# A change to a kernel

A Trainium2 kernel in Tile. Each change is traced through the code before it is run; then its result is given, and at the end why.

## The inputs

From the reference program:

~~~python
D_MODEL = 1024
BATCH = 1
SEQ = 512
DEPTH = 2
CHUNK = 64
N_META = 16
N_HEADS_A = 8
HEAD_DIM = 64
D_A = N_HEADS_A * HEAD_DIM
N_IDX_HEADS = 8
IDX_DIM = HEAD_DIM
TOPK_MAX = 256
POOL_WINDOWS = (2, 4, 8, 16)
N_POOL_GROUPS = len(POOL_WINDOWS)
D_B = D_MODEL // 2
POOL_GROUP_DIM = D_B // N_POOL_GROUPS
Q_BLOCK = 128
ROPE_THETA = 10000.0
EPS = 1e-6
NEG_INF = -1e30
IN_WIDTHS = (D_A, HEAD_DIM, HEAD_DIM, D_A, D_B, D_B, N_IDX_HEADS * IDX_DIM, IDX_DIM, N_IDX_HEADS, 2 * D_MODEL)
D_IN = sum(IN_WIDTHS)
kernel_name = 'hybrid_dsa_pool_gated_block'
_drawn_inputs = setup_inputs
def setup_inputs(seed: int = 0) -> dict:
    key = jax.random.key(seed)
    ks = jax.random.split(key, 12)
    def nrm(k, shape, scale):
        return scale * jax.random.normal(k, shape, jnp.float32)
    return {
        'x': nrm(ks[0], (BATCH, SEQ, D_MODEL), 1.0),
        'meta_tokens': nrm(ks[1], (N_META, D_MODEL), 1.0),
        'norm_gain': 1.0 + nrm(ks[2], (DEPTH, D_MODEL), 0.05),
        'w_in': nrm(ks[3], (DEPTH, D_MODEL, D_IN), D_MODEL ** -0.5),
        'q_norm_gain': 1.0 + nrm(ks[4], (DEPTH, HEAD_DIM), 0.05),
        'k_norm_gain': 1.0 + nrm(ks[5], (DEPTH, HEAD_DIM), 0.05),
        'pool_w': nrm(ks[6], (DEPTH, N_POOL_GROUPS, POOL_GROUP_DIM, POOL_GROUP_DIM), POOL_GROUP_DIM ** -0.5),
        'pool_b': nrm(ks[7], (DEPTH, D_B), 0.02),
        'pool_scale': 1.0 + nrm(ks[8], (DEPTH, D_B), 0.1),
        'w_branch_a': nrm(ks[9], (DEPTH, D_A, D_MODEL), D_A ** -0.5),
        'w_branch_b': nrm(ks[10], (DEPTH, D_B, D_MODEL), D_B ** -0.5),
        'w_out': nrm(ks[11], (DEPTH, D_MODEL, D_MODEL), D_MODEL ** -0.5),
    }
def setup_inputs(seed=0):
    import zlib
    import numpy as np
    out = dict(_drawn_inputs(seed))
    spreads = {}
    factors = {'q_norm_gain': 8.0, 'k_norm_gain': 8.0, 'pool_b': 6.016}
    for name, (base, spread) in spreads.items():
        noise = np.random.default_rng([zlib.crc32(name.encode()), seed]).standard_normal(out[name].shape)
        drawn = base * np.exp(spread * noise) if base else spread * noise
        out[name] = jnp.asarray(drawn.astype(out[name].dtype))
    for name, factor in factors.items():
        out[name] = (out[name] * factor).astype(out[name].dtype)
    return out
~~~

## The kernel

This version passes the check below. Parts that the changes do not touch are left out, as marked.

~~~python
from collections import deque
from contextlib import ExitStack, nullcontext
import concourse.bass as bass
import concourse.tile as tile
from concourse import mybir
from concourse._compat import with_exitstack
F32 = mybir.dt.float32
F32R = mybir.dt.float32r
AF = mybir.ActivationFunctionType
OP = mybir.AluOpType
AX = mybir.AxisListType
D = 1024
KT = D // 128
T = 528
NM = 16
NH = 8
HD = 64
EPS = 1e-6
BIG = 1e30
TAKEN = -3e38
IDX_SCALE = (NH ** -0.5) * (HD ** -0.5)
TOK = [(0, 16), (16, 128), (144, 128), (272, 128), (400, 128)]
HB = 272
# ... lines 24 to 30 stand in the diff
W1 = 4
LAG0 = 2
LAG2 = 3
FI = 6
QN = 2
R_IDX = 3
UF = 2
QI = 3
LEAD = 5
MIXED = 10
NK = [144, 272, 400, 528]
KPARTS = [[(0, 144)], [(0, 272)], [(0, 400)], [(0, 272), (272, 256)]]
KV = 200
class Metered:
    def __init__(self, engine, cost):
        self.engine, self.cost, self.us = engine, cost, 0.0
    def __getattr__(self, name):
        fn = getattr(self.engine, name)
        def call(*a, **k):
            self.us += self.cost(name, *a)
            return fn(*a, **k)
        return call
def cols(ap):
    n = 1
    for d in ap.shape[1:]:
        n *= d
    return n
def pe_cost(name, out, a, b):
    if name == "transpose":
        return 0.082 if a.dtype == F32R else 0.107
    n = cols(b)
    if a.dtype == F32R:
        return max(n / 2167, 0.107)
    return 4 * n / 2400 / (2 if out.shape[0] <= 64 else 1)
def dve_cost(name, out, a=None, *rest):
    if name == "memset":
        return 0.1
    n = max(cols(out), cols(a))
    return 0.15 + n * (0.00052 if name in ("tensor_copy", "tensor_scalar") else 0.00104)
@with_exitstack
def tile_block(ctx: ExitStack, tc: tile.TileContext, x, meta, w_in, pool_w, w_a, w_b, w_out, rows, hgain, c_tab, out):
    nc = tc.nc
    act, gp = nc.scalar, nc.gpsimd
    pe, dve = Metered(nc.tensor, pe_cost), Metered(nc.vector, dve_cost)
    one = ctx.enter_context(tc.tile_pool(name="one", bufs=1))
    wpool = ctx.enter_context(tc.tile_pool(name="wpool", bufs=2))
    tmp = ctx.enter_context(tc.tile_pool(name="tmp", bufs=2))
    psum = ctx.enter_context(tc.tile_pool(name="psum", bufs=4, space=bass.MemoryType.PSUM))
    ctx.enter_context(tc.manual_schedule(engines={mybir.EngineType.PE, mybir.EngineType.DVE}))
    def f(ap):
        return ap.bitcast(F32)
    BANKS = {"d": 3, "a": 4, "v": 1}
    def bank(tag, dt=F32):
        return psum.tile([128, 512], dt, tag=tag, name=tag, bufs=BANKS[tag])
    def w_rows(w, c0, cols):
# ... lines 86 to 92 stand in the diff
        chunks.append([(wi[:, :, 2176:2432], 0)])
# ... lines 94 to 100 stand in the diff
        first_mixed.add(len(chunks))
        mixed |= set(range(len(chunks), len(chunks) + MIXED))
        chunks += [[(wi[:, :, c:c + 256], 0)] for c in (640, 896, *mb, 2760, 3016, 3272, 3528)]
        chunks += [[(w_rows(w_a[l], c, 512), 0)] for c in (0, 512)]
        chunks += [[(w_rows(w_out[l], c, 256), 0)] for c in (0, 256, 512, 768)]
    W = {"load": 0, "prep": 0, "use": 0}
    raws, ready = {}, {}
    def w_place():
        c = W["load"]
        W["load"] += 1
        kt = chunks[c][0][0].shape[1]
        raws[c] = [wpool.tile([128, kt // 2, 2048 // kt], F32, tag="raw", name="raw", bufs=4) for s in range(2)]
        return c
    def w_fetch(c, s):
        kt = chunks[c][0][0].shape[1]
        if c in mixed:
            src, _ = chunks[c][0]
            for e in range(2):
                nc.sync.dma_start(quarters(c)[s][:, e], src[:, 4 * s:4 * s + 4, 128 * e:128 * e + 128])
            return
        for src, o in chunks[c]:
            nc.sync.dma_start(raws[c][s][:, :, o:o + src.shape[2]], src[:, s * kt // 2:(s + 1) * kt // 2, :])
# ... lines 123 to 129 stand in the diff
            for s in range(2):
                w_fetch(c, s)
    prep_q = deque()
    hold = [10 ** 6]
    popped = [0]
    progress = {}
    def prep_one():
        popped[0] += 1
        prep_q.popleft()()
    def w_tile():
        return wpool.tile([128, 1024], F32R, tag="w", name="w", bufs=8)
    def w_prep_enqueue(casts_first=False, after=None):
        c = W["prep"]
        if c >= len(chunks):
            return
        W["prep"] += 1
        kt = chunks[c][0][0].shape[1]
        cols = 2048 // kt
        if c in plain:
            return
        ready[c] = {}
        if c in mixed:
            prep_q.extend(mixed_prep(c))
            return
        parts = ready[c] = ([], [])
        def split(which):
            t = w_tile().rearrange("p (k e) -> p k e", e=cols)
            parts[which].extend(t[:, k] for k in range(kt // 2))
            return t
        his = {}
        def high(s):
            his[s] = split(0)
            act.copy(his[s], raws[c][s])
        def low(s):
            dve.tensor_sub(split(1), raws[c][s], f(his[s]))
            if s == 1 and c not in keep:
                del raws[c]
                w_load()
        def second():
            low(0)
            high(1)
        def minus(s):
            t = split(1)
            act.activation(t, raws[c][s], AF.Copy, scale=-1.0)
            gp.dma_start(t, raws[c][s], accum_op=OP.add)
        def plus(s):
            t = split(0)
            act.copy(t, raws[c][s])
            if s == 1:
                del raws[c]
                w_load()
        def highs():
            with tc.issue_after(after) if after else nullcontext():
                high(0)
                high(1)
        if casts_first:
            prep_q.extend((highs, lambda: low(0), lambda: low(1)))
        elif c in by_dma:
            prep_q.extend((lambda: minus(0), lambda: minus(1), lambda: plus(0)))
            if c in metas:
                prep_q.append(lambda: meta_queries(metas[c], raws[c]))
            prep_q.append(lambda: plus(1))
        else:
            prep_q.extend((lambda: high(0), second, lambda: low(1)))
    def mixed_prep(c):
        r0, r1 = quarters(c)
        blk = {"a11": r0[:, 0], "a21": r0[:, 1], "a12": r1[:, 0], "a22": r1[:, 1]}
        src = {"a11": "a11", "a12": "a12", "a22": "a22", "s3": "a11", "s2": "s2", "s1": "a21", "s4": "a12"}
        ops = ready[c]
        def hi(n):
            t = w_tile().rearrange("p (s k e) -> p s k e", s=2, k=4)
            ops[n] = t
            act.copy(t[:, 0], blk[src[n]])
        def lo(n):
            dve.tensor_sub(ops[n][:, 1], blk[src[n]], f(ops[n][:, 0]))
        def mix(eng, to, x, y, op):
            eng.tensor_tensor(blk[to], blk[x], blk[y], op=op)
        def i0():
            if c in first_mixed:
                sum_by_dma(blk["a21"], blk["a22"])
            hi("a11")
        def i1():
            lo("a11")
            hi("a12")
        def i2():
            lo("a12")
            blk["s2"] = tmp.tile([128, 544], F32, tag="L", name="s2", bufs=LB)[:, :512].rearrange(
                "p (k e) -> p k e", k=4)
            mix(dve, "s2", "a11", "a21", OP.add)
            sum_by_dma(blk["a12"], blk["s2"])
            mix(dve, "a11", "s2", "a22", OP.subtract)
        def i3():
            hi("s2")
        def i4():
            lo("s2")
            if c + 1 in mixed:
                r0, r1 = quarters(c + 1)
                sum_by_dma(r0[:, 1], r1[:, 1])
            hi("s1")
        def i5():
            lo("s1")
# ... lines 231 to 241 stand in the diff
        def counted(fn):
            def item():
                fn()
                progress[c] += 1
            return item
        progress[c] = 0
        return [counted(fn) for fn in (i0, i1, i2, i3, i4, i5, i6, i7, i8)]
    def flush_prep():
        while prep_q:
            prep_one()
    def chunk(ahead=True):
        flush_prep()
        c = W["use"]
        W["use"] += 1
        if ahead:
            w_prep_enqueue()
        return ready.pop(c)
    pend = deque()
    fill = deque()
    count = [0]
    rate = [1]
    def later(fn, n=2):
        pend.append((count[0] + n, fn))
    def pump(n=1):
        for _ in range(n):
            while fill:
                try:
                    next(fill[0])
                    break
                except StopIteration:
                    fill.popleft()
    credit = [0.0]
    sel = deque()
    spare, seen = [0.0], [0.0, 0.0]
    def half_done():
        credit[0] += rate[0] / 2
        n = int(credit[0])
        credit[0] -= n
        pump(n)
    def group_done():
        count[0] += 1
        due = [p for p in pend if p[0] <= count[0]]
        for p in due:
            pend.remove(p)
        for p in due:
            p[1]()
        if prep_q and hold[0]:
            hold[0] -= 1
            prep_one()
        half_done()
# ... lines 292 to 294 left out
        while spare[0] > 0 and sel:
            before = dve.us
            try:
                next(sel[0])
            except StopIteration:
                sel.popleft()
            spare[0] -= dve.us - before
        seen[1] = dve.us
    def flush():
        while pend:
            pend.popleft()[1]()
    def drain():
        while fill:
# ... lines 308 to 380 left out
    def tables(l, keys):
        if keys:
            gk = tmp.tile([128, 64], F32, tag="gk", name="gk", bufs=1)
            gp.tensor_scalar(gk, gains[:, 1, l], -0.125, None, op0=OP.mult)
# ... lines 385 to 389 left out
        s4 = stab.rearrange("p t (a d) -> p t a d", a=2)
        gp.tensor_tensor(Cg, ctab, bc(g), op=OP.mult)
        gp.tensor_tensor(Sg.rearrange("p t (a d) -> p t a d", a=2), s4, sw(g), op=OP.mult)
    def inv_rms(o, i, eng=gp):
        half = mhalf[:o.shape[0], :1].to_broadcast(list(o.shape))
        if i is not None:
            eng.tensor_scalar(o, i, EPS, None, op0=OP.add)
        return gp.tensor_tensor(o, o, half, op=OP.pow).ins
    hhi = one.tile([128, KT, T], F32R, name="hhi")
    hlo = one.tile([128, KT, T], F32R, name="hlo")
    H = hhi, hlo
    NF = [None]
    NM = []
# ... lines 403 to 414 left out
    def norm_half(l, hf, rstd, lag=1, pool=(1, 3, 5, 7), done=False):
        a, n = (0, HB) if hf == 0 else (HB, T - HB)
        column = (lambda k: None) if done else norm_cols(l, rstd, (0, 1, 2) if hf == 0 else (3, 4))
        nf = [NF[0][k // 4][:, k % 4, a:a + n] for k in range(KT)]
        for k in range(KT + lag):
# ... lines 420 to 422 left out
            if k >= lag:
                j = k - lag
                (gp if j in pool else dve).tensor_sub(hlo[:, j, a:a + n], nf[j], f(hhi[:, j, a:a + n]))
# ... lines 426 to 432 left out
    def meta_sum(ps, n, then):
        part = tmp.tile([128, HB], F32, tag="tt", name="part", bufs=6)
        act.copy(part[:, :n], ps[:, :n])
        def add():
# ... lines 437 to 439 left out
        later(add, 1)
    def meta_queries(g, raw):
# ... lines 442 to 444 left out
        later(lambda: meta_sum(ps, 256, lambda total: q_post(0, total, True, dst, g)), 1)
# ... lines 446 to 490 left out
    def kv_post(l, t, ps):
# ... lines 492 to 497 left out
        if l == 0:
            act.activation(ss[:m], ss[:m], AF.Relu, bias=e0[:m, t:t + 1])
            gp.tensor_tensor(rk0[:m, t:t + 1], ss[:m], mhalf[:m], op=OP.pow)
# ... lines 501 to 513 left out
        if t:
            act.activation(V[:, t - 1, :], ps[:, 64:128], AF.Copy, scale=half)
            if t == 1:
                act.activation(X0["w"], ps[:, 192:200], AF.Copy, scale=plain_)
                later(late_weights, 1)
# ... lines 519 to 521 left out
        else:
# ... lines 523 to 528 left out
            later(meta_values, 3)
        gp.tensor_tensor(t1[:m, :128], t1[:m, :128], t2[:m, :128], op=OP.add)
# ... lines 531 to 548 left out
        later(second, 1)
        later(third, 2)
        later(trans, 4)
    def q_post(t, ps, normed, dst, g=0):
# ... lines 553 to 562 left out
            sq = tmp.tile([128, HB], F32, tag="tt", name="sq", bufs=6)
            act.activation(sq[:m, :256], ps[:m, :256], AF.Square, scale=HD ** -0.5)
            ss = small(4, "ss4")
            rq = small(4, "rq")
        def norms():
            dve.tensor_reduce(ss[:m], sq[:m, :256].rearrange("p (h d) -> p h d", h=4), axis=AX.X, op=OP.add)
            inv_rms(rq[:m] if t == 0 else RQ[:, t - 1, 4 * g:4 * g + 4], ss[:m], dve)
        if normed and t == 0:
            norms()
        gp.tensor_tensor(t1[:m, :256], t1[:m, :256], t2[:m, :256], op=OP.add)
        if normed:
            qs = tmp.tile([128, 544], F32R, tag="L", name="qs", bufs=LB)[:, :512].rearrange("p (h c) -> p h c", h=4)
        else:
            qs = tmp.tile([128, 4, 128], F32R, tag="P", name="qs", bufs=PB)
        def second():
            if normed and t == 0:
                dve.tensor_tensor(v1, v1, rq[:m, :, None].to_broadcast([m, 4, 64]), op=OP.mult)
            act.copy(qs[:m, :, 0:64], v1)
            if normed and t:
                norms()
        def third():
            dve.tensor_sub(qs[:m, :, 64:128], v1, f(qs[:m, :, 0:64]))
        def trans():
            tp = bank("a", F32R)
            for h in range(4):
                pe.transpose(tp[:, h * 128:h * 128 + m], qs[:m, h, :], identr[:m, :m])
            act.copy(dst, f(tp).rearrange("p (h c) -> p h c", h=4)[:, :, :m])
        later(second, 1)
        later(third, QN if normed else QI)
        later(trans, QN + 1 if normed else QI + 1)
    SC = {}
    def index_steps(i, g, qS):
        n = NK[i]
        for hh in range(4):
            h = 4 * g + hh
            r = tmp.tile([128, 544], F32, tag="L", name="r", bufs=LB)
            for o, w in KPARTS[i]:
                ps = bank("a")
                pe.matmul(ps[:, :w], qS[:, hh, :], KI[0][:, 0, o:o + w], start=True, stop=False)
                pe.matmul(ps[:, :w], qS[:, hh, :], KI[0][:, 1, o:o + w], start=False, stop=True)
                e = min(w, n - o)
                act.activation(r[:, o:o + e], ps[:, :e], AF.Relu, scale=wab[:, i - 1, h:h + 1])
            later(lambda h=h, r=r: accumulate(i, h, r), 1)
            yield
    def accumulate(i, h, r):
        n = NK[i]
        if h == 0:
            SC[i] = tmp.tile([128, n], F32, tag=f"sc{i}", name=f"sc{i}", bufs=1)
            dve.tensor_scalar(SC[i], r[:, :n], wsg[:, i - 1, 0:1], 0.0, op0=OP.mult, op1=OP.add)
        else:
# ... lines 613 to 620 stand in the diff
        w4 = X0["w"].rearrange("p (g a b) -> p a g b", g=2, a=2)
        for a in range(2):
            pe.matmul(wp[64 * a:64 * a + 64, :4].rearrange("p (g b) -> p g b", g=2), ident[:, 64:128], w4[:, a],
                      start=True, stop=True)
        act.activation(X0["abs"], wp[:, :4], AF.Abs, scale=IDX_SCALE)
        act.activation(X0["sign"], wp[:, :4], AF.Sign, scale=-1.0)
    def late_queries(g, raw, now):
        ps = bank("d")
        for k in range(KT):
            for a in range(2):
                pe.matmul(ps[64 * a:64 * a + 64, :128], NF[0][k // 4][:, k % 4, 80:144],
                          raw[k // 4][:, k % 4, 128 * a:128 * a + 128], start=k == 0, stop=k == KT - 1,
                          skip_group_check=True)
        def post():
            p3 = ps[:, :128].rearrange("p (h d) -> p h d", h=2)
            t1 = tmp.tile([128, HB], F32, tag="tt", name="t1", bufs=6)
            t2 = tmp.tile([128, HB], F32, tag="tt", name="t2", bufs=6)
            v1 = t1[:, :128].rearrange("p (h d) -> p h d", h=2)
            dve.tensor_tensor(v1, p3, ctab0[:, None, :].to_broadcast([128, 2, 64]), op=OP.mult)
            dve.tensor_tensor(t2[:, :128].rearrange("p (h a d) -> p h a d", h=2, a=2), swapped(ps[:, :128], 2),
                              stab0.rearrange("p (a d) -> p a d", a=2)[:, None, :, :].to_broadcast([128, 2, 2, 32]),
                              op=OP.mult)
            gp.tensor_tensor(t1[:, :128], t1[:, :128], t2[:, :128], op=OP.add)
            qs = tmp.tile([128, 2, 128], F32R, tag="P", name="qs", bufs=PB)
            dst = tmp.tile([128, 2, 128], F32R, tag="B", name="q0", bufs=8)
            def trans():
                tp = bank("a", F32R)
                for b in range(2):
                    pe.transpose(tp[:, b * 128:b * 128 + 128], qs[:, b, :], identr)
                act.copy(dst, f(tp)[:, :256].rearrange("p (h c) -> p h c", h=2))
            later(lambda: act.copy(qs[:, :, 0:64], v1), 1)
            later(lambda: dve.tensor_sub(qs[:, :, 64:128], v1, f(qs[:, :, 0:64])), QI)
            later(trans, QI + 1)
            later(lambda: fill.append(late_scores(g, dst)), FI - 1)
        if now:
            post()
        else:
            later(post, 1)
    def late_scores(g, q):
        n = NK[0]
        for b in range(2):
            r = tmp.tile([128, 544], F32, tag="L", name="r", bufs=LB)
            ps = bank("a")
            pe.matmul(ps[:, :n], q[:, b, :], KI[0][:, 0, :n], start=True, stop=False)
            pe.matmul(ps[:, :n], q[:, b, :], KI[0][:, 1, :n], start=False, stop=True)
            e = 2 * g + b
            act.activation(r[:, n - 1::-1], ps[:, :n], AF.Relu, scale=X0["abs"][:, e:e + 1])
            later(lambda e=e, r=r: late_sum(e, r), 1)
            yield
    def late_sum(e, r):
        n = NK[0]
        if e == 0:
            SC[0] = tmp.tile([128, n], F32, tag="sc0", name="sc0", bufs=1)
            dve.tensor_scalar(SC[0], r[:, :n], X0["sign"][:, 0:1], 0.0, op0=OP.mult, op1=OP.add)
        else:
            dve.scalar_tensor_tensor(SC[0], r[:, :n], X0["sign"][:, e:e + 1], SC[0], op0=OP.mult, op1=OP.add)
        if e == 3:
            later(late_fold, 1)
# ... lines 679 to 686 left out
    def topk_steps(tiles):
        for rnd in range(16):
            now = [i for i in tiles if i or rnd < 2]
            m8 = {}
            for i in now:
                m8[i] = small(8, "m8")
                dve.max(m8[i], SC[i])
            yield
            for i in now:
                dve.match_replace(SC[i], m8[i], SC[i], TAKEN)
            yield
        for i in tiles:
            dve.tensor_scalar(SC[i], SC[i], TAKEN, BIG, op0=OP.not_equal if i else OP.is_equal, op1=OP.mult)
            if i == 0:
                dve.memset(SC[0][0:64, 0:64], BIG)
        yield
# ... lines 703 to 705 left out
    def attention(ensure):
        st, pvs, pms, turned = {}, {}, {}, []
        def logits(u):
# ... lines 709 to 714 left out
            for hh in range(2):
                h = 2 * j + hh
                qS = QS[i, h // 4][:, h % 4, :]
                for pi, (o, w) in enumerate(KPARTS[i]):
# ... lines 719 to 721 left out
                    st[u].append((hh, pi, o, w, ps))
        def soft(u):
# ... lines 724 to 726 left out
            L = {}
            for hh, pi, o, w, ps in st[u]:
# ... lines 729 to 731 left out
                dve.tensor_tensor_reduce(L[hh][:, o:o + e], ps[:, :e], SC[i][:, n - 1::-1] if i == 0 else SC[i][:, o:o + e], 1.0,
                                         3e38 if pi == 0 else mn[:, hh:hh + 1], op0=OP.add, op1=OP.min,
# ... lines 734 to 740 left out
        def scale(u):
# ... lines 742 to 746 left out
            for hh in range(2):
                act.activation(L[hh][:, 16:n], L[hh][:, 16:n], AF.Copy, scale=rs[:, hh:hh + 1])
                (gp if j < 3 else dve).tensor_scalar(pms[i][:, 2 * j + hh, :], L[hh][:, 0:16], rs[:, hh:hh + 1], None, op0=OP.mult)
            st[u] = L
        def turn(u):
            i = u // 4
            L = st[u]
            pts = []
            for b0 in range(1, i + 2, 2):
# ... lines 756 to 763 left out
                pts.append((bs, pt))
# ... lines 765 to 784 left out
        def gated(i):
# ... lines 786 to 788 left out
            split_q.append((s, 128))
        for u in range(-1, 17):
# ... lines 791 to 797 left out
            if u >= 1:
                turned.append(u - 1)
                if u % 4 == 0 or (u > 8 and u % 2 == 0):
                    while turned:
# ... lines 802 to 805 left out
            if u >= 1 and u % 4 == 0:
                while SIL["made"] < 8:
# ... lines 808 to 814 left out
    def meta_attn(qm):
# ... lines 816 to 840 left out
        split_q.append((0, 16))
        yield
    def sums_of_h(l, s0, n2):
        ts_ = one.tile([128, 2, 2, 4, T // 2], F32R, tag="R", name="hsum")
        c0, c1 = slice(s0, s0 + n2), slice(s0 + n2, s0 + 2 * n2)
        far = dram.tile([128, 2, 2, 2, n2], F32, name=f"far{l}")
        nf = NF[0]
        t1_ = []
        def sums(g):
            k = slice(2 * g, 2 * g + 2)
            a0, a1, b0, b1 = nf[0][:, k, c0], nf[0][:, k, c1], nf[1][:, k, c0], nf[1][:, k, c1]
            dve.tensor_tensor(a0, a0, a1, op=OP.subtract)
            dve.tensor_tensor(a1, b1, a1, op=OP.subtract)
            dve.tensor_tensor(b1, b1, a0, op=OP.add)
            dma(far[:, 0, g], a0)
            act.copy(ts_[:, 1, 0, k, :n2], a1)
            act.activation(ts_[:, 0, 0, k, :n2], b1, AF.Copy, scale=-1.0)
        def lows(g):
            k = slice(2 * g, 2 * g + 2)
            a1, b0, b1 = nf[0][:, k, c1], nf[1][:, k, c0], nf[1][:, k, c1]
            dve.tensor_tensor(b0, b1, b0, op=OP.subtract)
            dma(far[:, 1, g], b0)
            dve.tensor_sub(ts_[:, 1, 1, k, :n2], a1, f(ts_[:, 1, 0, k, :n2]))
            dve.scalar_tensor_tensor(ts_[:, 0, 1, k, :n2], b1, -1.0, f(ts_[:, 0, 0, k, :n2]), op0=OP.mult,
                                     op1=OP.subtract)
        back = {}
        def fetch(w, g):
            k = slice(2 * g, 2 * g + 2)
            t = SIL["a"][:, k, :n2] if w == 0 else sheet(T, "hsheet")[:, :2 * n2].rearrange("p (k c) -> p k c", k=2)
            back[w, g] = [(k, t)]
            for k, t in back[w, g]:
                dma(t, far[:, w, g, k.start - 2 * g:k.stop - 2 * g])
        def high(w, g):
            if w == 0 and not t1_:
                t1_.append(one.tile([128, 2, 4, T // 2], F32R, tag="Alo", name="hsum1"))
            for k, t in back[w, g]:
                act.copy(H[0][:, k, c1] if w else t1_[0][:, 0, k, :n2], t)
        def low(w, g):
            for k, t in back.pop((w, g)):
                hi, lo = [H[s][:, k, c1] if w else t1_[0][:, s, k, :n2] for s in range(2)]
                dve.tensor_sub(lo, t, f(hi))
        early = deque([lambda: sums(0), lambda: lows(0), lambda: sums(1), lambda: lows(1)])
        late = deque([lambda: fetch(1, 0), lambda: fetch(1, 1), lambda: high(1, 0), lambda: low(1, 0),
                      lambda: high(1, 1), lambda: low(1, 1), lambda: fetch(0, 0), lambda: fetch(0, 1)])
        def last_sum():
            for g in range(2):
                high(0, g)
            for g in range(2):
                low(0, g)
        operands = {
            "a11": lambda s, k: H[s][:, k, c0],
            "a12": lambda s, k: H[s][:, 4 + k, c0],
            "s4": lambda s, k: H[s][:, 4 + k, c1],
            "s1": lambda s, k: t1_[0][:, s, k, :n2],
            "s2": lambda s, k: ts_[:, 0, s, k, :n2],
            "s3": lambda s, k: ts_[:, 1, s, k, :n2],
            "a22": lambda s, k: H[s][:, k, c1],
# ... lines 898 to 905 stand in the diff
            c = W["use"]
            W["use"] += 1
            ops = ready[c]
            w_prep_enqueue()
            bs = [bank("d") for _ in range(3)]
            U, S, X = (bs[r] for r in ROLES[q % 3])
            done = [0]
            def product(ps, name, start):
                while progress[c] <= NEEDS[name]:
                    prep_one()
                B, wt = operands[name], ops[name]
                for k in range(4):
                    for e, (x, y) in enumerate(((0, 0), (0, 1), (1, 0))):
                        pe.matmul(ps[:, :n2], wt[:, x, k], B(y, k), start=start and k == e == 0,
# ... lines 920 to 925 stand in the diff
                    prep_one()
            def gate(eh, t, src, in_sheet):
                j = 2 * g + eh
                cs = slice(s0 + t * n2, s0 + (t + 1) * n2)
                sign = -1.0 if eh else 1.0
                if g < 0:
                    d = sa[:, 2 * q + eh, cs]
                    act.activation(d, src, AF.Tanh, scale=0.5)
                    def product_():
                        dve.scalar_tensor_tensor(d, d, sign, src, op0=OP.add, op1=OP.mult)
                        SIL["made"] += 1
                    later(product_, 2)
                elif g < 4:
                    th = src if in_sheet else sheet(n2, "th")[:, :n2]
                    act.activation(th, src, AF.Tanh, scale=0.5 * sign)
                    d = zb[:, j, cs]
                    later(lambda: dve.scalar_tensor_tensor(d, th, 1.0, d, op0=OP.add, op1=OP.mult), 2)
                else:
                    act.activation(ta[j - KT][:, cs], src, AF.Tanh, scale=0.5 * sign)
            def total(eh, t, ps, part):
                o = sheet(n2, "c")[:, :n2]
                dve.tensor_tensor(o, ps[:, :n2], part, op=OP.add)
                gate(eh, t, o, True)
            def out(ps, name):
                o = sheet(n2, name)[:, :n2]
                act.copy(o, ps[:, :n2])
                return o
            if g >= 4:
                for j in (2 * g - KT, 2 * g + 1 - KT):
                    ta[j] = tmp.tile([128, T], F32, tag="B", name="ta", bufs=8)
            product(U, "a11", True)
            p1 = out(U, "p1")
            end()
            product(X, "a12", True)
            end()
            product(U, "s2", False)
            u = out(U, "u2")
            total(0, 0, X, p1)
            end()
            product(S, "s1", True)
            p5 = out(S, "p5")
            end()
            if q == MIXED - 1:
                alos()
            product(U, "s3", False)
            total(1, 1, U, p5)
            end()
            product(S, "s4", False)
            end()
            product(U, "a22", False)
            total(0, 1, S, u)
            gate(1, 0, U[:, :n2], False)
            end()
            splits()
# ... lines 980 to 995 left out
    def x_roots(tiles):
# ... lines 997 to 1002 left out
        with tc.issue_after(inv_rms(rstd[:, c], ss0[:, c])):
            gp.tensor_scalar(e0[:, c], ss0[:, c], EPS, EPS * EPS, op0=OP.mult, op1=OP.add)
# ... lines 1005 to 1016 left out
    def first_keys():
# ... lines 1018 to 1036 left out
        dve.tensor_reduce(fold, ident.rearrange("p (j c) -> p c j", j=4), axis=AX.X, op=OP.add)
# ... lines 1038 to 1050 left out
        for b in range(2):
            NM.append(tmp.tile([128, 4, 32], F32, tag="pm", name="nm"))
# ... lines 1053 to 1056 left out
    def x_group(t):
        ps = bank("d")
        x_mm(ps, t, range(KT))
        later(lambda: kv_post(0, t, ps), 2)
# ... lines 1061 to 1063 left out
    for l in range(2):
# ... lines 1065 to 1068 left out
        def turn_rows(k):
# ... lines 1070 to 1076 left out
            later(leave, 1)
        rate[0] = R_IDX
        def index_queries(t, g, w):
            qi = tmp.tile([128, 4, 128], F32R, tag="B", name="qi", bufs=8)
            ps = tok_group(t, w)
            later(lambda: q_post(t, ps, False, qi), 1)
            later(lambda: fill.append(index_steps(t - 1, g, qi)), FI)
# ... lines 1084 to 1091 left out
        for t in (1, 2):
            later(lambda t=t, ps=pss[t]: kv_post(l, t, ps), 1)
        later(lambda ps=pss[0]: meta_sum(ps, KV, lambda total: kv_post(l, 0, total)), 1)
# ... lines 1095 to 1099 left out
        if l == 0:
# ... lines 1101 to 1119 left out
            order = ("q", 3), ("q", 4)
        else:
# ... lines 1122 to 1124 left out
            order = ("q", 2), ("k", 3), ("k", 4), ("q", 3), ("q", 4)
        for what, t in order:
            if what == "k":
                ps = plain_group(t, raws[kv])
                later(lambda t=t, ps=ps: kv_post(l, t, ps), 1)
# ... lines 1130 to 1145 left out
                dma(kept[:, k, :], RES[0][:, k, :])
            group_done()
        s0, n2 = (0, T // 2) if l == 0 else (16, (T - 16) // 2)
        early, late, last_sum, operands = sums_of_h(l, s0, n2)
        def queries(g):
            w = chunk()
            for t in range(1, 5):
                dst = QS[t - 1, g] = tmp.tile([128, 4, 128], F32R, tag="B", name="qq", bufs=8)
                ps = tok_group(t, w)
                later(lambda t=t, ps=ps, dst=dst: q_post(t, ps, True, dst, g), 1)
                group_done()
        tables(l, False)
        sb = one.tile([128, 4, T], F32, tag="D", name="silb")
        for c in range(2):
            w = chunk()
            for mi in range(2):
                j = 2 * c + mi
                for hf, a, n, o in halves:
                    ps = dense(w, mi, a, n)
                    th = sheet(n, "th")
                    act.activation(th[:, :n], ps[:, :n], AF.Tanh, scale=0.5)
                    later(lambda th=th, ps=ps, j=j, a=a, n=n: dve.scalar_tensor_tensor(
                        sb[:, j, a:a + n], th[:, :n], 1.0, ps[:, :n], op0=OP.add, op1=OP.mult), 1)
                    group_done()
                    if hf and early:
                        early.popleft()()
        pw = tmp.tile([128, 4, 128], F32, tag="B", name="pw", bufs=8)
        nc.sync.dma_start(pw, pool_w[l].rearrange("g c d -> c g d"))
        mhi = one.tile([128, 4, T], F32R, tag="Ahi", name="mhi")
        mlo = one.tile([128, 4, T], F32R, tag="Alo", name="mlo")
        def finish(j, u, cur):
            dve.scalar_tensor_tensor(cur[:, 16:544], cur[:, 16:544], 1.0 / (2 << j), u[:, 16:544], op0=OP.mult,
                                     op1=OP.subtract)
        def mix(j, u, pj, l=l, pw=pw, sb=sb, mhi=mhi, mlo=mlo, halves=halves):
            b = parT[:, 16 + 4 * l + j:17 + 4 * l + j]
            s = psc[:, 4 * l + j:4 * l + j + 1]
            pss = []
            for hf, a, n, o in halves:
                ps = bank("a")
                pe.matmul(ps[:, :n], pw[:, j, :], pj[:, 16 + a:16 + a + n], start=True, stop=True)
                pss.append(ps)
            def second():
                for (hf, a, n, o), ps in zip(halves, pss):
                    d = sb[:, j, a:a + n]
                    dve.scalar_tensor_tensor(d, ps[:, :n], b, d, op0=OP.add, op1=OP.mult)
                    act.activation(mhi[:, j, a:a + n], d, AF.Copy, scale=s)
            def third():
                for hf, a, n, o in halves:
                    dve.scalar_tensor_tensor(mlo[:, j, a:a + n], sb[:, j, a:a + n], s, f(mhi[:, j, a:a + n]),
                                             op0=OP.mult, op1=OP.subtract)
# ... lines 1196 to 1201 stand in the diff
                j = 2 * c + mi
                u = tmp.tile([128, 544], F32, tag="L", name="u", bufs=LB)
                gp.memset(u[:, 0:16], 0.0)
                for hf, a, n, o in full:
                    ps = dense(w, mi, a, n)
                    act.copy(u[:, 16 + a:16 + a + n], ps[:, :n])
                    group_done()
                cur, other = u, None
                for e in range(j + 1):
                    d = 1 << e
                    lo_ = 2 * d - 1
                    nxt = other if other is not None else tmp.tile([128, 544], F32, tag="L", name="us", bufs=LB)
                    gp.tensor_tensor(nxt[:, lo_:544], cur[:, lo_:544], cur[:, lo_ - d:544 - d], op=OP.add)
# ... lines 1215 to 1231 stand in the diff
                        sel.popleft()
            yield from attention(ensure)
            if l == 0:
                yield from meta_attn(qm)
        for _ in range(2):
            late.popleft()()
        late.appendleft(lambda: None)
        for c in range(2):
            w = chunk()
            if c == 1:
# ... lines 1242 to 1250 stand in the diff
                    if late and (l == 1 or hf):
                        late.popleft()()
                    group_done() if hf else half_done()
        hold[0] = 10 ** 6
        last_sum()
        ahi = one.tile([128, 4, T], F32R, tag="Ahi", name="ahi")
        alo = one.tile([128, 4, T], F32R, tag="Alo", name="alo")
        alo_q = []
        def splits():
            while split_q:
                a, n = split_q.pop(0)
                act.copy(ahi[:, :, a:a + n], sa[:, :, a:a + n])
                alo_q.append((a, n))
        def alos(keep=0):
# ... lines 1265 to 1271 stand in the diff
        flush()
        for c in range(2):
            w = chunk()
            for mi in range(4):
                j = 4 * c + mi
                for hf, a, n, o in (halves if l == 0 else [(0, 16, HB - 16, 0), (1, HB, T - HB, 0)]):
                    ps = dense(w, mi, a, n, (ahi, alo), 4, True)
                    d = ta[j][:, a:a + n]
                    dve.scalar_tensor_tensor(d, d, 1.0, ps[:, :n], op0=OP.add, op1=OP.mult)
                    dve.tensor_add(d, d, zb[:, j, a:a + n])
                    act.copy(hhi[:, j, a:a + n], d)
                    if j < KT - 1:
                        pool_end = gp.tensor_sub(hlo[:, j, a:a + n], d, f(hhi[:, j, a:a + n]))
                    else:
                        dve.tensor_sub(hlo[:, j, a:a + n], d, f(hhi[:, j, a:a + n]))
                    if hf:
                        group_done()
                if c == 0:
                    if mi == 0:
                        RES[0] = one.tile([128, KT, T] if l == 0 else [128, 4, D], F32, tag="R", name="res")
                    if l == 0:
                        for k in (2 * mi, 2 * mi + 1):
                            dma(RES[0][:, k, :], kept[:, k, :])
                    else:
                        dma(RES[0][:, mi, :], kept[128 * mi:128 * mi + 128, :])
        if l == 0:
            with tc.issue_after(pool_end.ins):
                tables(1, True)
            sq = tmp.tile([128, 544], F32, tag="L", name="sqs", bufs=LB)
            mm = one.tile([128, 5], F32, name="msq")
            dve.memset(mm, 1.0)
            def out_group(w, mi, j, halves):
                for hf, a, n, o in halves:
                    ps = dense(w, mi, a, n, late="k" if j == hf == 0 else False)
                    d = RES[0][:, j, a:a + n]
                    dve.scalar_tensor_tensor(d, ps[:, :n], 0.5, d, op0=OP.mult, op1=OP.add)
                    if j == 0:
                        act.activation(sq[:, a:a + n], d, AF.Square, scale=D ** -0.5)
                    elif j < KT - 1:
                        t = tmp.tile([128, HB], F32, tag="tt", name="tq", bufs=6)
                        act.activation(t[:, :n], d, AF.Square, scale=D ** -0.5)
                        gp.tensor_tensor(sq[:, a:a + n], sq[:, a:a + n], t[:, :n], op=OP.add)
                    else:
                        t = last[hf] = tmp.tile([128, HB], F32, tag="tt", name="tl", bufs=6)
                        act.activation(t[:, :n], d, AF.Square, scale=D ** -0.5)
                    group_done()
            last = {}
            def stats(hf):
                sp = bank("a")
                for t in ((0, 1, 2) if hf == 0 else (3, 4)):
# ... lines 1322 to 1326 left out
                for m, cc in ((16, slice(0, 1)), (128, slice(1, 3))) if hf == 0 else ((128, c),):
                    dve.tensor_scalar(mm[:m, cc], sp[:m, cc], EPS, None, op0=OP.add)
                inv_rms(mm[:, c], None)
            room[0] = one.tile([128, 4, 512], F32, tag="D", name="turned")
            for c in range(2):
                w = chunk()
                for mi in range(2):
                    out_group(w, mi, 2 * c + mi, halves)
                    later(lambda k=2 * c + mi: turn_rows(k), 2)
# ... lines 1336 to 1338 left out
            for hs in (halves[:1], halves[1:]):
# ... lines 1340 to 1344 left out
                if hs[0][0] == 0:
                    later(lambda: stats(0), 1)
                    later(lambda: norm_half(1, 0, mm, LAG2), 2)
            hooks = {0: lambda: stats(1), 1: lambda: norm_half(1, 1, mm, KT)}
        else:
            for c in range(4):
                w = chunk()
                for t in range(1, 5):
# ... lines 1353 to 1362 left out
                    dve.scalar_tensor_tensor(ot[:, :256], ps[:, :256], 0.5, rt, op0=OP.mult, op1=OP.add)
# ... lines 1364 to 1366 left out
_OUT = (1, 512, 1024)
# ... lines 1368 to 1390 left out
def kernel(**inputs):
# ... lines 1392 to 1400 left out
    for name, a in given:
        arrays[f"in_{name}_dram"] = a
        args.append(nc.dram_tensor(f"in_{name}_dram", a.shape, mybir.dt.from_np(a.dtype), kind="ExternalInput").ap())
    args.append(nc.dram_tensor("out_0_dram", _OUT, F32, kind="ExternalOutput").ap())
# ... lines 1405 to 1408 left out
~~~

## The check

Each version is built for the chip and then run in the instruction-level simulator with its race detector on. The run must end, and the outputs must be finite and agree with the reference within bounds. A version can fail by a data race, a semaphore race, a deadlock, NaN or inf, wrong values, a read of memory that it has not written, or a refusal by the build. The simulator fills memory that was never written with NaN and refuses most reads of bytes that still belong to an earlier tile. Tile gives a tile its slot at its first write; tiles of one tag take their slots in the order in which the code first writes them, while other ready work may be reordered; a deadlock over slots is found when the kernel is built.

## Change 1, to the kernel above

~~~diff
--- before.py
+++ after.py
@@ -24,7 +24,8 @@
 NCOL = 968
 LB = 6
 PB = 4
-R_ATT = (1.88, 1.65)
+R_ATT = (2.04, 1.82)
+ATT = 4
 FULL = 1.0
 CAP = 1.5
 W0 = 16
@@ -86,7 +87,7 @@
         return w.rearrange("(k p) e -> p k e", p=128)[:, :, c0:c0 + cols]
     chunks = []
     mixed, first_mixed, by_dma, plain, keep = set(), set(), set(), set(), set()
-    metas = {7: 0, 8: 1}
+    metas = {5: 0, 8: 1}
     for l in range(2):
         wi = w_rows(w_in[l], 0, w_in.shape[2])
         keep |= {len(chunks), len(chunks) + 2}
@@ -94,7 +95,7 @@
         plain.add(len(chunks))
         chunks.append([(wi[:, :, 512:640], 0), (wi[:, :, 2688:2816], 128)])
         mb = [3784, 4040, 4296, 4552]
-        order = [2432, 1664, 1920, 1408, 1152, 0, 256]
+        order = [2432, 1664, 1920, 0, 1408, 1152, 256]
         chunks += [[(wi[:, :, c:c + 256], 0)] for c in order]
         chunks += [[(w_rows(w_b[l], c, 512), 0)] for c in (0, 512)]
         by_dma |= set(range(len(chunks) - 8, len(chunks)))
@@ -123,7 +124,7 @@
     def quarters(c):
         return [t.rearrange("p k c -> p (k c)").rearrange("p (e k c) -> p e k c", e=2, k=4) for t in raws[c]]
     def sum_by_dma(to, x):
-        gp.dma_start(to, x, accum_op=OP.add)
+        tc.keep_in_program_order(gp.dma_start(to, x, accum_op=OP.add))
     def w_load():
         if W["load"] < len(chunks):
             c = w_place()
@@ -231,11 +232,11 @@
             hi("s3")
         def i6():
             lo("s3")
+        def i7():
             hi("s4")
-        def i7():
-            lo("s4")
             hi("a22")
         def i8():
+            lo("s4")
             lo("a22")
             del raws[c]
             w_load()
@@ -613,8 +614,8 @@
             dve.scalar_tensor_tensor(SC[i], r[:, :n], wsg[:, i - 1, h:h + 1], SC[i], op0=OP.mult, op1=OP.add)
         if h == NH - 1:
             dve.memset(SC[i][0:64, n - 64:n], -BIG)
-            if i % 2:
-                sel.append(topk_steps([i - 1, i]))
+            if i:
+                sel.append(topk_steps([0, 1] if i == 1 else [i]))
     X0 = {name: one.tile([128, n], F32, name=f"late_{name}") for name, n in (("w", NH), ("abs", 4), ("sign", 4))}
     def late_weights():
         wp = bank("a")
@@ -898,8 +899,8 @@
         }
         return early, late, last_sum, operands
     ROLES = [(0, 1, 2), (2, 0, 1), (1, 2, 0)]
-    NEEDS = {"a11": 1, "a12": 2, "s2": 4, "s1": 5, "s3": 6, "s4": 7, "a22": 8}
-    def mix_gates(sa, zb, ta, s0, n2, operands, splits, alos):
+    NEEDS = {"a11": 1, "a12": 2, "s2": 4, "s1": 5, "s3": 6, "s4": 8, "a22": 8}
+    def mix_gates(sa, zb, ta, s0, n2, operands, splits, alos, begin):
         base = popped[0] - progress[W["use"]]
         for q in range(MIXED):
             g = q - 2
@@ -920,6 +921,8 @@
                                   stop=k == 3 and e == 2, skip_group_check=True)
             def end():
                 done[0] += 1
+                if q == 0 and done[0] == ATT:
+                    begin()
                 group_done()
                 while prep_q and (popped[0] < base + 9 * q + LEAD + done[0] * 9 // 7 or
                                   (q == MIXED - 1 and done[0] > 4)):
@@ -1196,6 +1199,7 @@
             later(second, 1)
             later(third, 2)
         drain()
+        queries(0)
         for c in (1, 0):
             w = chunk()
             for mi in (1, 0):
@@ -1215,17 +1219,17 @@
                     other = cur if cur is not u else None
                     cur = nxt
                 gp.tensor_tensor(cur[:, 16:32], cur[:, 16:32], rect[:, j, :], op=OP.mult)
-                later(lambda j=j, u=u, cur=cur: finish(j, u, cur), UF + j // 2)
-                later(lambda j=j, u=u, cur=cur: mix(j, u, cur), UF + 1 + j // 2)
+                wait = UF + j // 2 - (j == 0)
+                later(lambda j=j, u=u, cur=cur: finish(j, u, cur), wait)
+                later(lambda j=j, u=u, cur=cur: mix(j, u, cur), wait + 1)
         zb = one.tile([128, KT, T], F32, tag="C", name="zb")
         ta = {}
-        queries(0)
         queries(1)
         sa = one.tile([128, 4, T], F32, tag="D", name="sila")
         SIL["a"], SIL["made"] = sa, 0
         def attend():
             def ensure(i):
-                while len(sel) > (1 if i < 2 else 0):
+                while len(sel) > min(3 - i, 2):
                     try:
                         next(sel[0])
                     except StopIteration:
@@ -1242,9 +1246,6 @@
                 hold[0] = 5
             for mi in range(4):
                 j = 4 * c + mi
-                if j == 6:
-                    fill.append(attend())
-                    rate[0] = R_ATT[l]
                 for hf, a, n, o in halves:
                     ps = dense(w, mi, a, n, (mhi, mlo), 4)
                     act.copy(zb[:, j, a:a + n], ps[:, :n])
@@ -1265,7 +1266,10 @@
             while len(alo_q) > keep:
                 a, n = alo_q.pop(0)
                 dve.tensor_sub(alo[:, :, a:a + n], sa[:, :, a:a + n], f(ahi[:, :, a:a + n]))
-        mix_gates(sa, zb, ta, s0, n2, operands, splits, alos)
+        def begin(l=l, attend=attend):
+            fill.append(attend())
+            rate[0] = R_ATT[l]
+        mix_gates(sa, zb, ta, s0, n2, operands, splits, alos, begin)
         drain()
         splits()
         alos()
~~~

### Trace

1. The hunks, in order.
 - Constants: `R_ATT` rises and `ATT = 4` is new.
 - `metas` moves from key 7 to key 5, and `order` moves column 0 to the fourth place.
 - `sum_by_dma` wraps its Pool DMA in `tc.keep_in_program_order`.
 - i6, i7, i8: `hi("s4")` moves to i7 and `lo("s4")` to i8 (tag "w", raw quarters).
 - `accumulate` appends three top-k generators where there were two.
 - `NEEDS["s4"]` goes from 7 to 8, and `mix_gates` gains `begin`, called in `end()`.
 - `queries(0)` moves before the pooling chunks (tags "B", "L", "tt", banks "a", "d").
 - The wait for j = 0 is one shorter.
 - `ensure` gets a new bound. Attention starts inside `mix_gates` and no longer at j == 6.

2. Chunk indices. Layer 0 has chunk 0 (2176), chunk 1 (plain keys), then `order` from index 2. The old list puts column 0 at 7 and 256 at 8, which agrees with `{7: 0, 8: 1}`. The new list gives 2432→2, 1664→3, 1920→4, 0→5, 1408→6, 1152→7, 256→8. Consumption is now silb 3 and 4, `queries(0)` 5, pool 6 and 7 (`for c in (1, 0)`), `queries(1)` 8, so each consumer gets its own columns. After `w_b` there are 11 chunks, and `by_dma` is 3..10. It holds 5 and 8, so the `c in metas` branch is reached.

3. Does `meta_queries(0)` now run before its tables exist? Eight "w" slots at four tiles a chunk allow about one chunk of lead, so chunk 5 is prepared while chunk 4 is used. `tables(l, False)` stands before the loop over chunks 3 and 4. `flush_prep()` in `chunk()` forces the last items before `ready.pop(5)`. The in-place edits of `NF` by `early` also happened before the old meta queries or beside them. The operand lines of `meta_queries` are left out, but `NM` is made as separate tiles in `first_keys`. Nothing printed fails.

4. Mixed preparation. `hi("s4")` reads `blk["a12"]`, changed for the last time in i2. i8 runs `lo("s4")` and `lo("a22")` before `del raws[c]`. `product` pops while `progress[c] <= NEEDS[name]`; for s4 that means nine items, so i8 is emitted before the matmuls read `wt[:, 1]`. With the old value 7, the low half would have been missing; 8 matches the move.

5. Slots of "w": seven tiles a chunk, eight slots, so operand m of chunk c+1 reuses the slot of operand m-1 of chunk c. Target in `end()`: 5 + done·9//7 items gives i0 of the next chunk at done 4, i1 at 5, i2 at 6, i3 and i4 at 7. i1 writes a12 and needs a11 of the old chunk, long consumed; i4 writes s1 and needs s2, consumed at done 3. i7 of the next chunk needs s3 and s4 of the old one, consumed in the previous round. At s4 (done 5) the target is already 11, so the raised `NEEDS` forces nothing early. No cycle.

6. `queries(0)` first, and tag "L" with six slots. Call C the count when it ends. `later(…, 1)` before a `group_done` fires in that same call, so q_post of t = 4 fires at C, its copy at C+1, its transpose at C+3. Pool j = 3 writes u3 after C, and two sums after C+2. By then the transposes of t = 1, 2, 3 are emitted; live are qs4, u3 and two sums. With two groups per j, finish(3) falls at C+5 and mix(3) at C+6. Live tiles stay at five or so through u2, u1, u0. The slots suffice in code order.

7. Does `dense` of `w_b` read `mlo` before `third` writes it? The queries between j = 0 and `w_b` shrink from eight groups to four. Let N be the count after j = 0. Now `wait = UF + 0 - 1 = 1`: finish at N+1, mix at N+2, second at N+3, third at N+4. `queries(1)` has four `group_done` calls, so third is emitted in the last of them, before the first `dense` with `(mhi, mlo)`. For j = 1: finish (N-2)+2 = N, mix N+1, third N+3; j = 2 ends at N+2. With the unshortened wait, j = 0 would have missed. The margin is zero groups, but it holds.

8. Banks "a", four: mix(2) at N, mix(1) at N+1, mix(0) at N+2, at most two banks each. second(2) is emitted at N+1, before mix(0), so at most four are pending. Its VectorE work does not depend on mix(0). `queries(1)` transposes first at N+4. No circular wait.

9. Tag "B", eight: pw, then eight QS. The last QS write comes from a transpose after `queries(1)`; pw's last matmul, mix(0), is at N+2. The order on PE frees pw's slot in time.

10. Top-k. `accumulate` appends `[0, 1]` at i = 1, then `[2]`, `[3]`. `min(3 - i, 2)` is 2, 2, 1, 0: ensure(0) and ensure(1) leave at most two generators, so `[0, 1]` is done; ensure(2) finishes `[2]`; ensure(3) all. `late_sum` for tile 0 is unchanged. The call of `ensure` stands in left-out lines; the printed bound suits one call per tile.

11. Late start of attention against `ta`. Gates from q = 6 write `ta` into "B" slots held by QS, freed by attention's logits, which come later on PE if attention lags. Could PE block? Each `group_done` credits rate/2. Layer 1 had 74·0.825 ≈ 61 steps in all; now it is 67·0.91 ≈ 61. At q = 6, done 2, old 48·0.825 = 39.6, new 41·0.91 = 37.3; at q = 9, old 56.9, new 56.4. Layer 0: old 64.9, new 62·1.02 = 63.2. At q = 6 only tile 0's queries must be gone, about a quarter of the way; at q = 9 tile 3's. The yields are left out, but the pace near the tight point differs by under two steps.

12. `SIL["made"]` reaches 8 early in q = 2; attention's u = 4 arrives later than before, so that wait is easier. `alo` shares tag "Alo" with `hsum1`; `alos()` still runs for the first time at q = 9 after the s1 product. `drain()` finishes whatever attention remains. `begin` binds `l` and `attend` by default arguments, and `done[0] == ATT` occurs once.

13. `keep_in_program_order` on an accumulating DMA: the Trainium skill warns that nothing holds the bytes of such a DMA between its read and write, so the semaphore is needed; Tile's tracked dependencies are not removed by this wrap. In program order, everything the DMA needs (raw loads, `s2`) is emitted earlier, so no cycle arises. Whether the method takes the returned object as given is not visible.

14. Weighing: every moved read has its writer first. The riskiest access is `dense` on `mlo[:, 0]`, closed by the shortened wait, with third at N+4. Residual doubts are the attention pace against `ta` slots (a deadlock if it lags) and the unseen method. The forecast is a pass.

Verdict before the run: it passes the check (chance of passing: 77 in 100).

### Result

The version passed the check. It also gave the right result on a Trainium2 chip.

## Why change 1 passed

A near version read memory that it had not written, or went out of bounds:

~~~text
RuntimeError: Attempt to read data for sbuf tensor mlo_1370 (id: 186) accessed memory that's potentially conflicting with
  - nf_200 (line 411, id: 44)
~~~

From that version to this one:

~~~diff
--- before.py
+++ after.py
@@ -1220,6 +1220,7 @@
                     cur = nxt
                 gp.tensor_tensor(cur[:, 16:32], cur[:, 16:32], rect[:, j, :], op=OP.mult)
-                later(lambda j=j, u=u, cur=cur: finish(j, u, cur), UF + j // 2)
-                later(lambda j=j, u=u, cur=cur: mix(j, u, cur), UF + 1 + j // 2)
+                wait = UF + j // 2 - (j == 0)
+                later(lambda j=j, u=u, cur=cur: finish(j, u, cur), wait)
+                later(lambda j=j, u=u, cur=cur: mix(j, u, cur), wait + 1)
         zb = one.tile([128, KT, T], F32, tag="C", name="zb")
         ta = {}
~~~

The riskiest place is the tail of the pooling work. With `queries(0)` moved ahead of the pooling chunks, only `queries(1)` lies between group j = 0 and the first `dense(w, mi, a, n, (mhi, mlo), 4)`, so four `group_done()` calls remain where there were eight.

Let N be the count once j = 0's groups are done. `wait = UF + j // 2 - (j == 0)` gives 1: finish at N+1, mix at N+2, `second` at N+3, `third` at N+4. That is the last call of `queries(1)`, so the writes of `mlo[:, 0]` are emitted before the first read, with no group to spare.

The near version kept `UF + j // 2` for j = 0: mix at N+3, `third` at N+5, after that first `dense`. The matmul then reads part of `mlo` that nothing has written and whose bytes still belong to an earlier tile. The message names this: `mlo_1370` "potentially conflicting with" `nf_200`. The reading instruction is not named; that `dense` is the only printed reader of `mlo`. The old order was protected by `queries(0)` standing after the pooling loop. The rule is the checker's, as the section on the check states it: most reads of bytes that still belong to an earlier tile are refused.

The trace in hindsight. The forecast was right. Step 7 decided it; its recount holds: `third` at N+4 with the shortened wait, N+5 without, against four calls in `queries(1)`. Its line "With the unshortened wait, j = 0 would have missed" is what the near version's run shows. One sentence of step 4 is false: "With the old value 7, the low half would have been missing". By step 5's own count the loop in `end()` has popped at least ten items after the fourth `end()` and eleven before the s4 product, so i8 with `lo("s4")` is emitted in time whichever value `NEEDS["s4"]` has; the raise to 8 is only a guard. Steps 3, 10 and 11 rested partly on left-out lines: the operands of `meta_queries`, the call of `ensure`, and the yields of `attention`. Step 13 could not see how `keep_in_program_order` takes the returned object. The pass settles these doubts for the checker, including the attention pace against the `ta` slots. The correct result on a chip agrees for that run.

To carry over. When work is moved out from between a counter-delayed writer and its reader, recount the `group_done()` calls that remain and compare them with the whole chain of `later` delays up to the last write.
